# Hybrid attention, convolution and expert layers, then modulated window-attention blocks

A Trainium2 kernel in Tile, and a series of changes to it. Each change is traced through the code, then its result is given.

The kernel keeps the activations feature-major in `hA` and runs `block1` (attention and convolution mixers, a gated feed-forward layer, routed experts), then two modulated blocks with `na` and `wa` attention. Weights stream through `unit`, which loads a `raw` tile and splits it into a rounded part and a remainder in `F32R` for the matmuls. The modulation vectors come from generators that `fill` advances in steps between other work: each strip is reduced over features, copied to `ev` and written to the DRAM tile `md` by DMAs on the gpsimd queue. `mod_cols` reads `md[i]` back, adds the bias, transposes it and stores it in `self.mod[:, i]`, which `mcol` hands to `modulated` and `ffn2`. The framework derives the waits between engines from tile accesses, and the tiles of one tag take its `bufs` slots in the order in which the code first writes them.

## The inputs

The reference program's inputs, by name, type and shape:

~~~text
x: float32 [1, 256, 1024]
meta_tokens: float32 [16, 1024]
emb_ln_g: float32 [1024]
emb_ln_b: float32 [1024]
rel_bias: float32 [32, 8]
w_in: float32 [2, 1024, 3840]
conv_dw: float32 [2, 31, 512]
conv_b: float32 [2, 512]
conv_ln_g: float32 [2, 512]
conv_ln_b: float32 [2, 512]
sinks: float32 [2, 8]
w_attn_proj: float32 [2, 512, 1024]
w_conv_proj: float32 [2, 512, 1024]
w_out: float32 [2, 1024, 1024]
ln1_g: float32 [2, 1024]
ln1_b: float32 [2, 1024]
ffn_w_gate: float32 [1, 1024, 2816]
ffn_w_up: float32 [1, 1024, 2816]
ffn_w_down: float32 [1, 2816, 1024]
router: float32 [1, 1024, 8]
moe_w_gate: float32 [1, 8, 1024, 1408]
moe_w_up: float32 [1, 8, 1024, 1408]
moe_w_down: float32 [1, 8, 1408, 1024]
ln2_g: float32 [2, 1024]
ln2_b: float32 [2, 1024]
c_2: float32 [1, 1024]
ctx_2: float32 [1, 256, 1024]
c_ctx_2: float32 [1024]
w_mod_2: float32 [2, 1024, 9216]
b_mod_2: float32 [2, 9216]
ln_g_2: float32 [2, 3, 1024]
ln_b_2: float32 [2, 3, 1024]
ffn_w_in_2: float32 [2, 2, 1024, 5632]
ffn_w_out_2: float32 [2, 2, 2816, 1024]
na_w_qkv_2: float32 [1, 1024, 3072]
na_w_o_2: float32 [1, 1024, 1024]
na_rpb_2: float32 [1, 16, 15, 31]
wa_w_qkv_2: float32 [1, 1024, 1536]
wa_w_o_2: float32 [1, 1024, 1024]
wa_sinks_2: float32 [1, 16]
~~~

## The kernel

This version passes the check below. Parts that the changes do not touch are left out, as marked.

~~~python
import functools
import itertools
import math
from contextlib import ExitStack, contextmanager, nullcontext
import numpy as np
import concourse.bass as bass
import concourse.tile as tile
from concourse import mybir
from concourse._compat import with_exitstack
from concourse.masks import make_identity
F32 = mybir.dt.float32
F32R = mybir.dt.float32r
U32 = mybir.dt.uint32
I32 = mybir.dt.int32
AF = mybir.ActivationFunctionType
OP = mybir.AluOpType
PSUM = bass.MemoryType.PSUM
AX = mybir.AxisListType.X
P = 128
D = 1024
KD = D // P
SEQ = 256
N_META = 16
L = N_META + SEQ
CTX = 256
W2 = SEQ + CTX
LAT, CT = N_META, L
WID = 2 * L
NH1, NKV1 = 8, 2
NH2, NKV2 = 16, 4
HD = 64
WINDOW = 128
CONV_CH = 512
KC = CONV_CH // P
CONV_W = 31
PAD = CONV_W - 1
N_BUCKETS = 32
D_FF = 2816
NE = 8
D_EXP = 1408
GRID_W = 64
NA_KH, NA_KW = 8, 16
NA_ROWS = 7
HURRY = 600
FIRST = {mybir.EngineType.PE, mybir.EngineType.DVE, mybir.EngineType.Activation, mybir.EngineType.Pool}
PAR = [("emb_ln_g", D), ("emb_ln_b", D), ("ln1_g", 2 * D), ("ln1_b", 2 * D), ("ln2_g", 2 * D), ("ln2_b", 2 * D),
       ("conv_b", 2 * CONV_CH), ("conv_ln_g", 2 * CONV_CH), ("conv_ln_b", 2 * CONV_CH), ("c_2", D), ("c_ctx_2", D),
       ("ln_g_2", 6 * D), ("ln_b_2", 6 * D)]
ALPHA = 4 ** 0.25
EPS = 1e-5
FFN_RES = 0.5
NEG = -1e30
NMOD = 9
WB = L + P
TOK1 = [(0, 16), (16, 128), (144, 128)]
TOK2 = [(0, 128), (128, 128)]
PARTS = [(0, 8), (8, 8), (16, 6)]
PARTS2 = [(0, 6), (6, 6), (12, 4), (16, 6)]
def shape_constants():
# ... lines 60 to 81 left out
    c["mask2"] = np.tile(col, (1, 6))
# ... lines 83 to 108 left out
def halves(n):
    return [(0, SEQ), (SEQ, CTX)] if n == W2 else [(0, n)]
class Net:
    def __init__(self, ctx, tc, a):
        self.tc, self.nc, self.a = tc, tc.nc, a
        self.cp = ctx.enter_context(tc.tile_pool(name="const", bufs=1))
        self.raws = ctx.enter_context(tc.tile_pool(name="raws", bufs=1))
        self.wp = ctx.enter_context(tc.tile_pool(name="weights", bufs=1))
        self.ps = ctx.enter_context(tc.tile_pool(name="psum", bufs=2, space=PSUM))
# ... lines 118 to 123 left out
    def pool(self, name, **kw):
        return self.tc.tile_pool(name=name, bufs=1, reuse_waits="tile", **kw)
    @contextmanager
    def weights(self, parts):
        with ExitStack() as es:
            if parts > 2:
                wx = es.enter_context(self.pool("wx"))
                self.turns = itertools.cycle([(self.wp, 2), (wx, parts - 2)] + [(self.wp, 2)] * (parts == 3))
            else:
                self.turns = itertools.cycle([(self.wp, 2)])
            yield
    def unit(self, src, kc, ncol):
        nc = self.nc
        raw = self.raws.tile([P, kc, ncol], F32, name="raw", tag="raw", bufs=4)
        nc.sync.dma_start(out=raw, in_=src)
        wp, bufs = next(self.turns)
        w = wp.tile([P, 2, kc, ncol], F32R, name="wt", tag="wt", bufs=bufs)
        nc.scalar.activation(w[:, 0], raw, AF.Copy)
        nc.vector.tensor_sub(w[:, 1], raw, w[:, 0])
        return w[:, 0], w[:, 1]
    def wslice(self, w, k0, kc, c0, n):
        return w[k0 * P:(k0 + kc) * P, c0:c0 + n].rearrange("(k p) n -> p k n", p=P)
    def mm_ps(self):
        return self.pm.tile([P, 512], F32, name="mm", tag="mm", bufs=self.nmm)
    def tr_ps(self):
        return self.ps.tile([P, 512], F32, name="tr", tag="tr", bufs=2)
    def x_ps(self, tag, bufs=1):
        return self.px.tile([P, 512], F32, name=tag, tag=tag, bufs=bufs)
    def back_ps(self):
        return self.x_ps(*next(self.backs)) if self.backs else self.tr_ps()
    def s_ps(self):
        return self.x_ps("sc", self.nsc)
    def pv_ps(self):
        return self.x_ps("pv", self.npv)
    def wm_ps(self):
        return self.x_ps("wm")
    @contextmanager
    def main_banks(self, n):
        self.nmm = n
        with self.pool(f"mm{n}", space=PSUM) as self.pm:
            yield
    @contextmanager
    def banks(self, name):
        with self.pool(name, space=PSUM) as self.px:
            yield
# ... lines 169 to 194 left out
    def stats(self, src, n, f):
        st = self.ln.tile([P, 2, 6], F32, name="st", tag="st", bufs=4)
        for i in range(f // 512):
            self.nc.vector.bn_stats(out=st[:n, i], in_=src(i))
        return st
    def moments(self, st, n, f):
        nc = self.nc
        mv = self.ln.tile([P, 3], F32, name="mv", tag="mv", bufs=4)
# ... lines 203 to 205 left out
        return mv
    def center(self, xt, mv, n, f):
        nc = self.nc
        nc.vector.tensor_scalar(xt[:n, :f], xt[:n, :f], mv[:n, 0:1], mv[:n, 2:3],
                                op0=OP.subtract, op1=OP.mult)
    def to_tokens(self, r, cols, n, kc):
        nc = self.nc
        xt = self.ln.tile([P, kc * P], F32, name="xt", tag="xt", bufs=self.xtb)
# ... lines 214 to 223 left out
    def to_features(self, xs, toks, kc, evac, later=None):
        b0 = toks[0][0]
        tot = toks[-1][0] + toks[-1][1] - b0
        held = []
        for k in range(kc):
            if tot > 256 or k % 2 == 0:
                pt = self.back_ps()
            o = 256 * (k % 2) if tot <= 256 else 0
            for (t0, n), xt in zip(toks, xs):
                self.nc.tensor.transpose(pt[:, o + t0 - b0:o + t0 - b0 + n], xt[:n, k * P:(k + 1) * P],
                                         self.ident[:n, :n])
            evac(k, pt[:, o:o + tot])
            if later:
                held.append((k, pt[:, o:o + tot]))
                while len(held) > self.lag or k == kc - 1 and held:
                    later(*held.pop(0))
    def norm(self, r, c0, toks, evac, kc=KD):
        xs = []
        for t0, n in toks:
            xs.append(self.to_tokens(r, c0 + t0, n, kc))
        self.to_features(xs, toks, kc, *(evac if isinstance(evac, tuple) else (evac,)))
        return xs
    def affine_out(self, g, b, ga, ba, u, ra, c0, n):
        nc = self.nc
        sl = slice(c0, c0 + n)
        def evac(k, pt):
            t = self.ln.tile([P, 272], F32, name="ut", tag="ut", bufs=2)[:, :n]
            nc.scalar.activation(t, pt, AF.Identity, scale=g[:, k:k + 1], bias=b[:, k:k + 1])
            nc.vector.tensor_copy(u[0][:, k, sl], t)
            nc.vector.tensor_sub(u[1][:, k, sl], t, u[0][:, k, sl])
        def later(k, pt):
            if k % 3 == 2:
                nc.vector.tensor_scalar(ra[:, k, sl], pt, ga[:, k:k + 1], ba[:, k:k + 1], op0=OP.mult, op1=OP.add)
            else:
                nc.scalar.activation(ra[:, k, sl], pt, AF.Identity, scale=ga[:, k:k + 1], bias=ba[:, k:k + 1])
        return (evac, later) if ra is not None else evac
    def consts(self):
        self.ident = self.cp.tile([P, P], F32, name="ident")
        make_identity(self.nc, self.ident)
        self.mhalf = self.cp.tile([P, 1], F32, name="mhalf")
        self.nc.vector.memset(self.mhalf, -0.5)
    def params(self):
# ... lines 266 to 270 left out
        self.cols = cp.tile([P, n], F32, name="cols")
        self.colsA = cp.tile([P, n], F32, name="colsA")
        nc.sync.dma_start(out=self.cols, in_=a["par"])
        self.sk1 = cp.tile([P, 2, NH1], F32, name="sk1")
        nc.scalar.dma_start(out=self.sk1.rearrange("p a b -> p (a b)"),
                            in_=bass.AP(tensor=a["sinks"].tensor, offset=a["sinks"].offset, ap=[[0, P], [1, 16]]))
        self.sk2 = cp.tile([P, NH2], F32, name="sk2")
        nc.scalar.dma_start(out=self.sk2,
                            in_=bass.AP(tensor=a["wa_sinks_2"].tensor, offset=a["wa_sinks_2"].offset, ap=[[0, P], [1, 16]]))
    def scaled_params(self, pool):
        nc, a = self.nc, self.a
        hc = self.cp.tile([P, 2, 2, KC], F32, name="hc")
        self.half = hc
        for i in range(2):
            for j, nm in enumerate(("conv_ln_g", "conv_ln_b")):
                nc.vector.tensor_scalar(hc[:, i, j], self.col(nm, 4 * i, 4), 0.5, None, op0=OP.mult)
        self.dw = pool.tile([P, 2, KC, CONV_W], F32, name="dw")
        dw = self.dw.rearrange("p i k j -> p (i k j)")
        nc.sync.dma_start(out=dw, in_=a["taps"])
        nc.vector.tensor_scalar(dw, dw, 0.5, None, op0=OP.mult)
    def col(self, name, i=0, n=KD, scaled=False):
        c = self.at[name] + i
        return (self.colsA if scaled else self.cols)[:, c:c + n]
    def silu_c(self):
        nc, cp, tc = self.nc, self.cp, self.tc
        s = cp.tile([P, KD, 32], F32, name="csilu")
        nc.vector.memset(s, 0.0)
        for t, nm in enumerate(("c_2", "c_ctx_2")):
            th = cp.tile([P, KD], F32, name=f"ct{t}")
            nc.scalar.activation(th, self.col(nm), AF.Tanh, scale=0.5)
            nc.vector.scalar_tensor_tensor(th, th, 1.0, self.col(nm), op0=OP.add, op1=OP.mult)
            nc.vector.tensor_scalar(s[:, :, t], th, 0.5, None, op0=OP.mult)
        self.mod = cp.tile([P, 2, 2, NMOD * KD], F32, name="mod")
        self.csilu = s
        self.md = tc.dram_tile([2, 2, NMOD * D], F32, name="md")
    def modulation(self, pool, i):
        nc, a, md, s = self.nc, self.a, self.md, self.csilu
        QW = 1536
        for qd in range(NMOD * D // QW):
            pt = self.wm_ps()
            for k in range(KD):
                raw = pool.tile([P, QW], F32, name="wm", tag="wm", bufs=self.nwm)
                nc.sync.dma_start(out=raw, in_=a["w_mod_2"][i, k * P:(k + 1) * P, qd * QW:(qd + 1) * QW])
                for j in range(4):
                    nc.tensor.matmul(pt[32 * j:32 * j + 32, :384], s[:, k, :], raw[:, j * 384:(j + 1) * 384],
                                     start=k == 0, stop=k == KD - 1, tile_position=(0, 32 * j))
                if k < KD - 1:
                    yield
            ev = pool.tile([P, 384], F32, name="wme", tag="wme", bufs=2)
            nc.scalar.activation(ev, pt[:, :384], AF.Copy)
            for t in range(2):
                with self.tc.issue_after(self.bias_read.ins) if qd + 6 * i < 4 else nullcontext():
                    nc.gpsimd.dma_start(out=md[i, t, qd * QW:(qd + 1) * QW].rearrange("(j n) -> j n", j=4),
                                        in_=ev[t:P:32])
            yield
    def mod_cols(self, pool, i):
        nc, a, md = self.nc, self.a, self.md
        rows = pool.tile([P, D], F32, name="mrow", tag="xt", bufs=self.xtb)
        rows = rows[:72, :3 * P].rearrange("r (t c) -> r t c", c=P)
        nc.gpsimd.dma_start(out=rows[:, 0:2], in_=md[i].rearrange("t (r c) -> r t c", c=P))
        nc.gpsimd.dma_start(out=rows[:, 2], in_=a["b_mod_2"][i].rearrange("(r c) -> r c", c=P))
        pt = self.tr_ps()
        for t in range(2):
            nc.vector.tensor_add(rows[:, t], rows[:, t], rows[:, 2])
            nc.tensor.transpose(pt[:, t * P:t * P + 72], rows[:, t], self.ident[:72, :72])
        for t in range(2):
            nc.vector.tensor_copy(self.mod[:, i, t], pt[:, t * P:t * P + 72])
    mods = None
    def fill(self, n=1):
        for _ in range(n):
            if self.mods is not None and next(self.mods, self) is self:
                self.mods = None
    def mcol(self, i, t, j):
        return self.mod[:, i, t, j * KD:(j + 1) * KD]
    def modulated(self, i, t, js, g, b, nm):
        nc = self.nc
        G = self.cp.tile([P, KD], F32, name=f"G{nm}")
        B = self.cp.tile([P, KD], F32, name=f"B{nm}")
        sh, sc = self.mcol(i, t, js), self.mcol(i, t, js + 1)
        if g is None:
            nc.vector.tensor_scalar(G, sc, 1.0, None, op0=OP.add)
            return G, sh
        nc.vector.scalar_tensor_tensor(G, sc, 1.0, g, op0=OP.add, op1=OP.mult)
        nc.vector.scalar_tensor_tensor(B, sc, 1.0, b, op0=OP.add, op1=OP.mult)
        nc.vector.tensor_add(B, B, sh)
        return G, B
    def bias1_in(self, bp):
        nc, a = self.nc, self.a
        self.bias_in = []
        for nm, src, shape in (("oh", "onehot", [N_BUCKETS, WB]), ("rb", "rel_bias", [N_BUCKETS, NH1]),
                               ("mask1", "mask1", [P, 432])):
            t = bp.tile(shape, F32, name=nm)
            nc.scalar.dma_start(out=t, in_=a[src])
            self.bias_in.append(t)
    def bias1(self, pool, bp):
        nc, a, tc = self.nc, self.a, self.tc
        oh, rb, mask = self.bias_in
        B = pool.tile([P, NH1, 432], F32, name="bias1")
        pt = self.tr_ps()
        nc.tensor.matmul(pt[:NH1, :WB], rb, oh, start=True, stop=True)
        fr = bp.tile([NH1, WB], F32, name="fr")
        nc.vector.tensor_copy(fr, pt[:NH1, :WB])
        fd = tc.dram_tile([NH1, P, WB], F32, name="fd")
        nc.gpsimd.dma_start(out=fd, in_=fr.unsqueeze(1).to_broadcast([NH1, P, WB]))
        tiles = ((0, 16, L - 1, 16), (16, 144, L - 1 - 16, P), (160, 272, L - 1 - 144, P))
        for b0, n, x0, rows in tiles:
            self.bias_read = nc.gpsimd.dma_start(out=B[:rows, :, b0:b0 + n],
                                                 in_=bass.AP(tensor=fd.tensor, offset=fd.offset + x0,
                                                             ap=[[WB - 1, rows], [P * WB, NH1], [1, n]]))
        for b0, n, x0, rows in tiles:
            m = mask[:rows, b0:b0 + n].unsqueeze(1).to_broadcast([rows, NH1, n])
            nc.gpsimd.tensor_add(B[:rows, :, b0:b0 + n], B[:rows, :, b0:b0 + n], m)
        return B
    def embed(self):
        nc, a = self.nc, self.a
        xs = []
        x = a["x"].rearrange("b (t p) d -> p (b t) d", p=P)
        for i, (t0, n) in enumerate(TOK1):
            xt = self.ln.tile([P, D], F32, name="xt", tag="xt", bufs=self.xtb)
            nc.sync.dma_start(out=xt[:n], in_=a["meta_tokens"] if i == 0 else x[:, i - 1])
            xs.append(xt)
            if i == 0:
                self.params()
        todo = []
        for (t0, n), xt in zip(TOK1, xs):
            mv = self.moments(self.stats(lambda i: xt[:n, i * 512:(i + 1) * 512], n, D), n, D)
            todo.append((xt, mv, n, D))
            if len(todo) > 1:
                self.center(*todo.pop(0))
        nc.vector.tensor_scalar(self.colsA, self.cols, ALPHA, None, op0=OP.mult)
        self.center(*todo.pop(0))
        return xs
    def attention1(self, i, pool, q, kT, vtok, B, o):
        nc = self.nc
        tiles = [(0, 16, 16, 0), (16, 128, 144, 16), (144, 128, 272, 160)]
        for q0, n, nk, b0 in tiles[i:]:
            for g in range(NKV1):
                S, m, rs = [], pool.tile([P, 4], F32, name="m1", tag="m1", bufs=2), \
                    pool.tile([P, 8], F32, name="rs1", tag="rs1", bufs=2)
                for hh in range(4):
# ... lines 411 to 416 left out
                    sb = pool.tile([P, L], F32, name="sb", tag="sb", bufs=6)
# ... lines 418 to 436 left out
                PTm = pool.tile([16, 4, P], F32, name="ptm", tag="ptm", bufs=2)
                nc.vector.tensor_copy(PTm[:, :, :n], pm[:16].rearrange("p (h q) -> p h q", h=4)[:, :, :n])
                if nch:
                    for hh in range(4):
# ... lines 441 to 444 left out
                        PTb = pool.tile([P, 2, P], F32, name="ptb", tag="ptb", bufs=4)
# ... lines 446 to 459 left out
    def mixer1(self, i, pool, hA, u, B):
# ... lines 461 to 465 left out
        kT = pool.tile([P, 2, L], F32, name="kT", tag="kT")
        vT = pool.tile([P, L], F32, name="vT", tag="vT")
        vtok = pool.tile([P, 3, P], F32, name="vtok", tag="vtok")
# ... lines 469 to 480 left out
        hp = pool.tile([P, KC, PAD + L], F32, name="hp", tag="hp")
        nc.vector.memset(hp[:, :, 0:PAD], 0.0)
        for c in range(2):
            def val_evac(m, pt):
                nc.scalar.activation(hp[:, 2 * c + m, PAD:], pt, AF.Copy)
            def gate_evac(m, pt):
                th = pool.tile([P, L], F32, name="th", tag="th", bufs=2)
# ... lines 488 to 493 left out
        def q_evac(m, pt):
            nc.scalar.activation(q[:, m, c0:c0 + n], pt, AF.Copy, scale=HD ** -0.5)
# ... lines 496 to 498 left out
        gt = [pool.tile([P, KD, L], F32, name=f"gt{s}", tag=f"gt{s}") for s in range(2)]
        for s in range(2):
            def g_evac(m, pt):
                nc.scalar.activation(gt[s][:, m, c0:c0 + n], pt, AF.Tanh, scale=0.5)
# ... lines 503 to 511 left out
        def conv_evac(k, pt):
            th = pool.tile([P, L], F32, name="th", tag="th", bufs=2)[:, :n]
            y = pool.tile([P, L], F32, name="cy", tag="cy", bufs=2)[:, :n]
# ... lines 515 to 521 left out
        def pa_evac(m, pt):
            g = gt[0][:, m, c0:c0 + n]
            nc.vector.scalar_tensor_tensor(g, g, 1.0, pt, op0=OP.add, op1=OP.mult)
# ... lines 525 to 531 left out
        def r_evac(m, pt):
            r = hA[:, m, c0:c0 + n]
            nc.vector.tensor_add(r, r, pt)
        self.linear(a["w_out"][i], 0, D, mix, c0, n, r_evac)
    def swiglu(self, pool, wa, ca, wv, cv, wd, u, c0, n, out_evac, parts=PARTS, scale_by=None, hbufs=10):
        nc = self.nc
        for pi, (f0, fn) in enumerate(parts):
            hid = []
            for c in range(0, fn, 2):
# ... lines 541 to 543 left out
                for m in range(m2):
                    pa = self.prod(ua, m, u, c0, n, KD)
                    pv = self.prod(uv, m, u, c0, n, KD)
                    t = pool.tile([P, n], F32, name="sl", tag="sl", bufs=2)
# ... lines 548 to 551 left out
                    hh = pool.tile([P, 1, n], F32R, name="hh", tag="hh", bufs=hbufs)
                    hl = pool.tile([P, 1, n], F32R, name="hl", tag="hl", bufs=hbufs)
# ... lines 554 to 565 left out
    def add_evac(self, hA, c0, n):
        def f(pi, m, pt):
            r = hA[:, m, c0:c0 + n]
            self.nc.vector.tensor_add(r, r, pt)
        return f
    def route(self, pool, rp, h32):
        nc, a = self.nc, self.a
        rt = rp.tile([P, KD, NE], F32, name="rt")
        nc.scalar.dma_start(out=rt, in_=a["router"][0].rearrange("(k p) e -> p k e", p=P))
        tri = rp.tile([P, 2 * P], F32, name="tri")
        nc.scalar.dma_start(out=tri, in_=a["tri"])
        self.slots = pool.tile([P, 2, P], F32, name="slots")
# ... lines 578 to 580 left out
        NX = NE + 3
        wgt = pool.tile([P, 2, NX], F32, name="wgt")
        msk = rp.tile([P, 2, NE], F32, name="msk")
        lg = rp.tile([P, 2, NE], F32, name="lg")
        mx = rp.tile([P, 2, 8], F32, name="mx")
        mi = rp.tile([P, 2, 8], U32, name="mi")
        fi = rp.tile([P, 2, 2], F32, name="fi")
        g = rp.tile([P, 2, 4], F32, name="g")
        tw = rp.tile([P, 2, 2, NE], F32, name="tw")
# ... lines 590 to 592 left out
        lt = pool.tile([P, 512], F32, name="lt", tag="sl", bufs=2)[:NE, :SEQ]
# ... lines 594 to 613 left out
        pos = pool.tile([P, 2, NX], F32, name="pos")
# ... lines 615 to 625 left out
        ov = rp.tile([P, NE], F32, name="ov")
        rank = rp.tile([P, NE], F32, name="rank")
        sel = rp.tile([P, 4, NE], F32, name="sel")
        big = rp.tile([P, NE, NE], F32, name="big")
# ... lines 630 to 636 left out
        for x in (pos, wgt):
            pr = rp.tile([P, 2, 3, NE], F32, name="pr", tag="pr", bufs=2)
# ... lines 639 to 641 left out
        ix = rp.tile([P, 4], F32, name="ix")
# ... lines 643 to 645 left out
        over = pool.tile([1, 4], I32, name="over")
        nc.vector.tensor_copy(over, ix[0:1])
        return pos, wgt, over
    def moe(self, pool, xs, h32, hA):
        nc = self.nc
        rows = []
        for j, nm in enumerate(("ln1_g", "ln1_b")):
            ap = self.a[nm]
            rows.append(pool.tile([P, D], F32, name=f"r{nm}", tag=f"y{j}", bufs=2))
# ... lines 655 to 657 left out
        xh = pool.tile([P, 2, D], F32R, name="xh")
        xl = pool.tile([P, 2, D], F32R, name="xl")
# ... lines 660 to 663 left out
        self.identr = pool.tile([P, P], F32R, name="identr")
        nc.vector.tensor_copy(self.identr, self.ident)
        args = (pool, pos, wgt, xh, xl)
        es = [nc.values_load(over[0:1, j:j + 1], engines=[mybir.EngineType.SP], min_val=0, max_val=NE - 1)
              for j in range(3)]
        n = nc.values_load(over[0:1, 3:4], min_val=0, max_val=3)
        runs = [[(e, 0), (e + 1, 0)] for e in range(0, NE, 2)] + [[(NE, P), (NE + 1, P)]]
        cur, late = self.dispatch(*args, runs[0]), None
        for j in range(NE // 2):
# ... lines 673 to 679 left out
            if j == 2:
# ... lines 681 to 691 left out
    def dispatch(self, pool, pos, wgt, xh, xl, todo):
        nc = self.nc
        perm = pool.tile([P, 2, 2, P], F32R, name="perm", tag="perm", bufs=2)
        permT = pool.tile([P, 2, SEQ], F32R, name="permT", tag="permT", bufs=2)
        ws = pool.tile([P, 2], F32, name="ws", tag="ws", bufs=2)
        for i in range(2):
            e, s0 = todo[min(i, len(todo) - 1)]
            for t in range(2):
                nc.vector.tensor_scalar(perm[:, t, i], self.slots[:, s0 // P], pos[:, t, e:e + 1], None,
                                        op0=OP.is_equal)
        c0 = CT if todo[0][0] in (0, 4) else LAT
        u = [x[:, :, c0:c0 + 2 * P] for x in self.V]
        for k in range(0, KD, 2):
            for i, x in enumerate((xh, xl)):
                pt = self.x_ps("ga", 2)
                for j in range(2):
                    for t in range(2):
                        nc.tensor.matmul(pt[:, j * SEQ:(j + 1) * SEQ], x[:, t, (k + j) * P:(k + j + 1) * P],
                                         perm[:, t].rearrange("p e s -> p (e s)"), start=t == 0, stop=t == 1)
                dst, src = u[i][:, k:k + 2], pt.rearrange("p (k s) -> p k s", k=2)
                if i:
                    nc.vector.tensor_copy(dst, src)
                else:
                    nc.scalar.activation(dst, src, AF.Copy)
        pw = self.x_ps("ga", 2)
        for i, (e, s0) in enumerate(todo):
            for t in range(2):
                nc.tensor.matmul(pw[:, i:i + 1], perm[:, t, i].bitcast(F32), wgt[:, t, e:e + 1],
                                 start=t == 0, stop=t == 1)
        nc.vector.tensor_copy(ws[:, :len(todo)], pw[:, :len(todo)])
        for i in range(len(todo)):
            pt = self.px.tile([P, SEQ], F32R, name="trr", tag="ga", bufs=2)
            for t in range(2):
                nc.tensor.transpose(pt[:, t * P:(t + 1) * P], perm[:, t, i], self.identr)
            nc.scalar.activation(permT[:, i], pt.bitcast(F32), AF.Copy)
        return u, permT, ws
    def expert(self, pool, e, cur, s, late):
# ... lines 729 to 731 left out
        hT = [pool.tile([P, D_EXP // P, P], F32R, name=f"hT{i}", tag=f"hT{i}") for i in range(2)]
        for c in range(0, D_EXP, 512):
# ... lines 734 to 739 left out
            t = pool.tile([P, 512], F32, name="sl", tag="sl", bufs=2)
# ... lines 741 to 747 left out
        y = [pool.tile([P, D], F32R, name=f"y{i}", tag=f"y{i}", bufs=2) for i in range(2)]
# ... lines 749 to 766 left out
    def by_slots(self, w, e, uh, ul, kc, c, cn, pt):
        nc = self.nc
        for k0 in range(0, kc, 4):
            kn = min(4, kc - k0)
            src = w[0, bass.ds(e, 1), k0 * P:(k0 + kn) * P, c:c + cn].rearrange("e (k p) n -> p (e k) n", p=P)
            hi, lo = self.unit(src, kn, cn)
            for k in range(kn):
                first, last = k0 + k == 0, k0 + k == kc - 1
                nc.tensor.matmul(pt[:, :cn], uh[:, k0 + k], hi[:, k], start=first, stop=False)
                nc.tensor.matmul(pt[:, :cn], ul[:, k0 + k], hi[:, k], start=False, stop=False)
                nc.tensor.matmul(pt[:, :cn], uh[:, k0 + k], lo[:, k], start=False, stop=last)
    def ffn2(self, i, j, hA, n, after, order=(0, 1)):
        nc, a = self.nc, self.a
        w, wd = a["ffn_w_in_2"][i, j], a["ffn_w_out_2"][i, j]
        gs = halves(n)
        gates = []
        for t in range(len(gs)):
            g = self.cp.tile([P, KD], F32, name=f"fg{i}{j}{t}")
            nc.vector.tensor_scalar(g, self.mcol(i, t, 2 + 6 * j), FFN_RES, None, op0=OP.mult)
            gates.append(g)
        def evac(m, pt, g):
            for t, (c0, cn) in enumerate(gs):
                if g[0] <= c0 < g[0] + g[1]:
                    r = hA[:, m, c0:c0 + cn]
                    nc.vector.scalar_tensor_tensor(r, pt[:, c0 - g[0]:c0 - g[0] + cn], gates[t][:, m:m + 1], r,
                                                   op0=OP.mult, op1=OP.add)
        def up(hid, ua, uv, g):
            sl = slice(g[0], g[0] + g[1])
            for m in range(2):
                pa = self.prod(ua, m, self.U, *g, KD)
                pv = self.prod(uv, m, self.U, *g, KD)
                t = pool.tile([P, n], F32, name="sl", tag="sl", bufs=2)[:, :g[1]]
                nc.scalar.activation(t, pa, AF.Silu)
                nc.vector.tensor_mul(t, t, pv)
                self.split(t, hid[m][0][:, sl], hid[m][1][:, sl])
        def down(hid, wt, c, g):
            for m in range(wt[0].shape[-1] // P):
                pt = self.mm_ps()[:, :g[1]]
                for k, (hh, hl) in enumerate(hid):
                    self.mm3(pt, wt[0][:, k, m * P:(m + 1) * P], wt[1][:, k, m * P:(m + 1) * P],
                             hh[:, g[0]:g[0] + g[1]], hl[:, g[0]:g[0] + g[1]], k == 0, k == len(hid) - 1)
                evac(c // P + m, pt, g)
        with self.pool("ffn") as pool:
            for pi, (f0, fn) in enumerate(PARTS2):
                hid = [[pool.tile([P, n], F32R, name=nm, tag=nm, bufs=8) for nm in ("hh", "hl")] for _ in range(fn)]
                todo = []
                for c in range(0, fn, 2):
                    ua = self.unit(self.wslice(w, 0, KD, (f0 + c) * P, 256), KD, 256)
                    uv = self.unit(self.wslice(w, 0, KD, D_FF + (f0 + c) * P, 256), KD, 256)
                    todo.append((c, ua, uv))
                    if pi == c == 0 and len(gs) == 2:
                        continue
                    for g in ([gs[x] for x in order] if len(todo) == 2 else [(0, n)]):
                        for c_, ua, uv in todo:
                            up(hid[c_:c_ + 2], ua, uv, g)
                    todo = []
                if pi < len(PARTS2) - 1 or len(gs) == 1:
                    for c in range(0, D, 256):
                        down(hid, self.unit(self.wslice(wd, f0, fn, c, 256), fn, 256), c, (0, n))
                else:
                    wts = [(c, self.unit(self.wslice(wd, f0, fn, c, 256), fn, 256)) for c in range(0, D, 256)]
                    for gi, g in enumerate(gs):
                        for c, wt in wts:
                            down(hid, wt, c, g)
                        after(gi)
    def ln2(self, i, j, hA, nxt):
        g, b = self.col("ln_g_2", (3 * i + j) * KD), self.col("ln_b_2", (3 * i + j) * KD)
        ga, ba = (self.col(nm, (3 * i + j) * KD, scaled=True) for nm in ("ln_g_2", "ln_b_2"))
        def f(t):
            G, B = self.modulated(nxt[0], t, nxt[1], g, b, f"{i}{j}{t}")
            c0 = t * SEQ
            self.norm(hA, c0, TOK2, self.affine_out(G, B, ga, ba, self.U, hA, c0, SEQ))
        return f
    def stack_q(self, dst, src, scale=1.0):
        nc = self.nc
        nc.scalar.activation(dst[0:HD], src, AF.Copy, scale=scale)
        nc.vector.scalar_tensor_tensor(dst[HD:P], src, scale, dst[0:HD], op0=OP.mult, op1=OP.subtract)
    def stack_k(self, kh, kl, src):
# ... lines 845 to 849 left out
    def scores(self, pool, it):
# ... lines 851 to 856 left out
        st = pool.tile([P, 4], F32, name="st4", tag="st4", bufs=6)
# ... lines 858 to 867 left out
        Pt = pool.tile([P, 512], F32, name="Pt", tag="Pt", bufs=5)
# ... lines 869 to 892 left out
    def attend(self, pool, items, fill):
        n = len(items)
        Pt = {}
        for i in range(n + 5):
# ... lines 897 to 900 left out
            if 0 <= i - 3 < n:
                it = items[i - 3]
                if it["t"] == 0:
                    PT = pool.tile([P, 4, SEQ], F32, name="PT", tag="PT", bufs=2)
# ... lines 905 to 912 left out
            if i < n - 1:
                fill(i)
    def mixer_out(self, i, w_o, hA, n, after):
        nc = self.nc
        def evac(m, pt, g):
            for t, (c0, cn) in enumerate(halves(n)):
                if g[0] <= c0 < g[0] + g[1]:
                    r = hA[:, m, c0:c0 + cn]
                    nc.vector.scalar_tensor_tensor(r, pt[:, c0 - g[0]:c0 - g[0] + cn], self.mcol(i, t, 5)[:, m:m + 1], r,
                                                   op0=OP.mult, op1=OP.add)
        wts = [(c, self.unit(self.wslice(w_o, 0, KD, c, 256), KD, 256)) for c in range(0, D, 256)]
        for gi, g in enumerate(halves(n)):
            for c, wt in wts:
                for m in range(2):
                    evac(c // P + m, self.prod(wt, m, self.U, *g, KD), g)
            after(gi)
    def na_bias(self, pool):
        nc, a = self.nc, self.a
        self.rp = self.tc.dram_tile([NH2 * NA_ROWS, GRID_W, P], F32, name="rp")
        r = pool.tile([NH2 * NA_ROWS, P], F32, name="rpr")
        nc.vector.memset(r, 0.0)
        src = a["na_rpb_2"][0]
        for h in range(NH2):
            nc.sync.dma_start(out=r[h * NA_ROWS:(h + 1) * NA_ROWS, 48:48 + 2 * NA_KW - 1],
                              in_=src[h, NA_KH - 4:NA_KH + 3])
        nc.gpsimd.dma_start(out=self.rp, in_=r.unsqueeze(1).to_broadcast([NH2 * NA_ROWS, GRID_W, P]))
    def ahead(self, n):
        return self.tc.high_priority(offset=n) if n else nullcontext()
    def interleave(self, gens, length):
        left = [length] * len(gens)
        def need(j):
            for g in gens[:j + 1]:
                for _ in g:
                    pass
        def fill(j, rest):
            if j < len(gens):
                n = -(-left[j] // rest)
                left[j] -= n
                for _ in itertools.islice(gens[j], n):
                    pass
# ... lines 953 to 980 left out
    def na(self, i):
# ... lines 982 to 984 left out
        with self.pool("na") as pool, self.tc.manual_schedule(engines={mybir.EngineType.PE}):
            mask = pool.tile([P, 384], F32, name="mask2")
            nc.gpsimd.dma_start(out=mask, in_=a["mask2"])
            o32 = pool.tile([P, 6, W2], F32, name="o32")
# ... lines 989 to 991 left out
            def products(g4):
                gs = halves(W2) if g4 == 0 else [(0, W2)]
                st[g4] = hs = [[pool.tile([P, W2], F32R, name=nm, tag=nm, bufs=6) for nm in ("qst", "khh", "kll")]
                               for _ in range(4)]
                vt = pool.tile([P, 4, 256], F32, name="v2", tag="v2", bufs=2)
# ... lines 997 to 1000 left out
                        def q_evac(pt):
                            with self.ahead(HURRY if cn < W2 and c0 == 0 else 0):
                                for s in range(2):
                                    self.stack_q(hs[2 * m + s][0][:, c0:c0 + cn], pt[s * HD:(s + 1) * HD], -HD ** -0.5)
# ... lines 1005 to 1020 left out
            def bias(h):
                hk = pool.tile([P, 384], F32, name="hk2", tag="hk2", bufs=4)
# ... lines 1023 to 1069 left out
    def wa(self, i):
        nc, a = self.nc, self.a
        w = a["wa_w_qkv_2"][0]
        DQ, DKV = NH2 * HD, NKV2 * HD
        with self.pool("wa") as pool, self.tc.manual_schedule(engines={mybir.EngineType.PE}):
            rope = pool.tile([P, 2 * SEQ], F32, name="rope")
            rot = pool.tile([P, P], F32, name="rot")
            mask = pool.tile([P, 2, W2], F32, name="mask3")
# ... lines 1078 to 1080 left out
            nsk = pool.tile([P, NH2], F32, name="nsk")
            nc.vector.tensor_scalar(nsk, self.sk2, -1.0, None, op0=OP.mult)
            vt = pool.tile([P, 4, DKV], F32, name="v3")
            o32 = pool.tile([P, 6, SEQ], F32, name="o33")
            khs = [[pool.tile([P, W2], F32R, name=f"{nm}{kv}") for nm in ("kh", "kl")] for kv in range(NKV2)]
            def roped(pt, scale, put):
                x = pool.tile([P, SEQ], F32, name="rx", tag="rx", bufs=3)
# ... lines 1088 to 1092 left out
                y = pool.tile([P, SEQ], F32, name="ry", tag="ry", bufs=2)
# ... lines 1094 to 1110 left out
                        def put(x, c0=c0, cn=cn, m=m):
                            for s in range(2):
                                kh, kl = (z[:, c0:c0 + cn] for z in khs[2 * m + s])
                                self.stack_k(kh, kl, x[s * HD:(s + 1) * HD])
# ... lines 1115 to 1120 left out
            def queries(g4):
# ... lines 1122 to 1124 left out
                for m in range(2):
                    def put(x):
                        for s in range(2):
                            q = pool.tile([P, SEQ], F32R, name="qst", tag="qst", bufs=8)
# ... lines 1129 to 1166 left out
    def final(self, hA, out):
# ... lines 1168 to 1170 left out
        for nm in ("ln_g_2", "ln_b_2"):
            t = self.ln.tile([P, D], F32, name=f"row_{nm}")
# ... lines 1173 to 1183 left out
        for t0, pts, mv in todo:
            xt = self.ln.tile([P, D], F32, name="xt", tag="xt", bufs=self.xtb)
            for h in range(2):
                sl = slice(512 * h, 512 * h + 512)
                nc.vector.scalar_tensor_tensor(xt[:, sl], pts[h], mv[:, 0:1], gb[0][:, sl], op0=OP.subtract, op1=OP.mult)
                nc.vector.scalar_tensor_tensor(xt[:, sl], xt[:, sl], mv[:, 2:3], gb[1][:, sl], op0=OP.mult, op1=OP.add)
                nc.sync.dma_start(out=out[0, t0:t0 + P, sl], in_=xt[:, sl])
    def run(self, out):
        a = self.a
        self.consts()
        with ExitStack() as es:
            hA = self.block1(es)
            h2 = hA[:, :, LAT:LAT + W2]
            self.xtb = 3
            self.U = [x[:, :, LAT:LAT + W2] for x in self.V]
            with self.ffn_phase(4):
                g, b, ga, ba = self.ln_cols("ln2", 1)
                G, B = self.modulated(0, 0, 0, g, b, "in0")
                self.norm(h2, 0, TOK2, self.affine_out(G, B, ga, ba, self.U, h2, 0, SEQ))
                self.ffn2(0, 0, h2, W2, self.ln2(0, 0, h2, (0, 3)), order=(1, 0))
            self.nsc, self.npv, self.norm_eng = 3, 1, self.nc.vector
            with self.weights(2), self.main_banks(2), self.banks("pn"):
                self.na(0)
            with self.ffn_phase(4):
                self.mixer_out(0, a["na_w_o_2"][0], h2, W2, self.ln2(0, 1, h2, (0, 6)))
                self.ffn2(0, 1, h2, W2, self.ln2(0, 2, h2, (1, 0)))
                self.ffn2(1, 0, h2, W2, self.ln2(1, 0, h2, (1, 3)))
            with self.weights(2), self.main_banks(2), self.banks("pw"):
                self.wa(1)
            with self.ffn_phase(4):
                self.mixer_out(1, a["wa_w_o_2"][0], h2, SEQ, self.ln2(1, 1, h2, (1, 6)))
                self.ffn2(1, 1, h2, SEQ, lambda t: None)
                self.final(h2, out)
    @contextmanager
    def ffn_phase(self, parts):
        with self.weights(parts), self.main_banks(3), self.banks("pf"), self.pool("ln2", side="right") as self.ln:
            self.lag, self.backs = 4, itertools.repeat(("tb", 3))
            yield
            self.lag, self.backs = 0, None
    def block1(self, es):
        nc, a = self.nc, self.a
        self.act = es.enter_context(self.pool("act", side="right"))
        hA = self.act.tile([P, KD, WID], F32, name="hA")
        u = self.V = [self.act.tile([P, KD, WID], F32R, name=f"u{s}") for s in range(2)]
        with ExitStack() as e1:
            e1.enter_context(self.main_banks(2))
            with ExitStack() as e2:
                e2.enter_context(self.banks("px1"))
                self.backs, self.lag = itertools.cycle([("sc", 2), ("sc", 2), ("pv", 1)]), 1
                bpool = e2.enter_context(self.pool("bias", side="right"))
                mp = e2.enter_context(self.pool("modw", side="right"))
                with self.weights(2):
                    with self.pool("ln") as self.ln:
                        with self.pool("bprep", side="right") as bp, self.tc.manual_schedule(engines=FIRST):
                            self.bias1_in(bp)
                            xs = self.embed()
                            self.to_features(xs, TOK1, KD, *self.affine_out(*self.ln_cols("emb_ln", 0), u, hA, 0, L))
                            self.scaled_params(bpool)
                            self.silu_c()
                            B = self.bias1(bpool, bp)
                        self.mods = itertools.chain(self.modulation(mp, 0), self.modulation(mp, 1))
                    with self.pool("mix1") as pool, self.pool("lnc") as self.ln:
                        self.mixer1(0, pool, hA, u, B)
                with self.weights(3):
                    with self.pool("ln") as self.ln:
                        self.norm(hA, 0, TOK1, self.affine_out(*self.ln_cols("ln1", 0), u, hA, 0, L))
                    self.fill(4)
                    with self.pool("ffn1") as pool:
                        self.swiglu(pool, a["ffn_w_gate"][0], 0, a["ffn_w_up"][0], 0, a["ffn_w_down"][0],
                                    u, 0, L, self.add_evac(hA, 0, L))
                with self.weights(2):
                    with self.pool("ln") as self.ln:
                        self.norm(hA, 0, TOK1, self.affine_out(*self.ln_cols("ln2", 0), u, hA, 0, L))
                        self.mod_cols(self.ln, 0)
                    self.fill(4)
                    with self.pool("mix1") as pool, self.pool("lnc") as self.ln:
                        self.mixer1(1, pool, hA, u, B)
                self.fill(96)
            self.backs = itertools.cycle([("pg", 1), ("pu", 1), ("ga", 2), ("ga", 2)])
            g, b, ga, ba = self.ln_cols("ln1", 1)
            with self.weights(3), self.pool("moe") as pool, self.banks("pm"):
                h32 = hA[:, :, CT:CT + SEQ]
                def h_evac(k, pt):
                    nc.vector.tensor_scalar(h32[:, k], pt, g[:, k:k + 1], b[:, k:k + 1],
                                            op0=OP.mult, op1=OP.add)
                    nc.scalar.activation(hA[:, k, LAT:CT], pt, AF.Identity, scale=ga[:, k:k + 1],
                                         bias=ba[:, k:k + 1])
                self.xtb = 2
                with self.pool("ln", side="right") as self.ln:
                    xs = self.norm(hA, LAT, TOK2, h_evac)
                    self.backs, self.lag = None, 0
                    self.moe(pool, xs, h32, hA)
        return hA
    def enter_ctx(self, hA):
        nc = self.nc
        ctxp = self.a["ctx_2"].rearrange("b (t p) d -> p (b t) d", p=P)
        xs = []
        for t in range(2):
            xt = self.ln.tile([P, D], F32, name="xc", tag="xt", bufs=self.xtb)
            nc.sync.dma_start(out=xt, in_=ctxp[:, t])
            xs.append(xt)
        G, B = self.modulated(0, 1, 0, None, None, "in1")
        ev = self.affine_out(G, B, None, None, self.V, None, CT, CTX)
        def later(k, pt):
            nc.scalar.activation(hA[:, k, CT:CT + CTX], pt, AF.Copy, scale=ALPHA)
        self.to_features(xs, TOK2, KD, ev, later)
        self.mod_cols(self.ln, 1)
    def ln_cols(self, nm, i):
        return [self.col(f"{nm}_{x}", i * KD, scaled=sc) for sc in (False, True) for x in ("g", "b")]
@with_exitstack
def kernel_body(ctx: ExitStack, tc: tile.TileContext, a, out):
    Net(ctx, tc, a).run(out)
_INS = ["x", "meta_tokens", "rel_bias", "w_in",
        "sinks", "w_attn_proj", "w_conv_proj", "w_out", "ln1_g", "ln1_b", "ffn_w_gate", "ffn_w_up", "ffn_w_down",
        "router", "moe_w_gate", "moe_w_up", "moe_w_down", "ctx_2", "w_mod_2",
        "b_mod_2", "ln_g_2", "ln_b_2", "ffn_w_in_2", "ffn_w_out_2", "na_w_qkv_2", "na_w_o_2", "na_rpb_2",
        "wa_w_qkv_2", "wa_w_o_2", "wa_sinks_2"]
def kernel(**inputs):
    import concourse.bacc as _bacc
    from concourse.bass_utils import run_bass_kernel_spmd as _run
    nc = _bacc.Bacc("TRN2", target_bir_lowering=False, num_devices=1)
    arrays, args = {}, {}
    for name in _INS:
        arr = np.ascontiguousarray(inputs[name])
        arrays[f"in_{name}_dram"] = arr
        args[name] = nc.dram_tensor(f"in_{name}_dram", arr.shape, mybir.dt.from_np(arr.dtype),
# ... lines 1310 to 1312 left out
    for name, arr in laid.items():
        arrays[f"in_{name}_dram"] = arr = np.ascontiguousarray(arr)
        args[name] = nc.dram_tensor(f"in_{name}_dram", arr.shape, mybir.dt.from_np(arr.dtype),
                                    kind="ExternalInput").ap()
    for name, arr in shape_constants().items():
        arrays[f"const_{name}_dram"] = arr
        args[name] = nc.dram_tensor(f"const_{name}_dram", arr.shape, mybir.dt.from_np(arr.dtype),
                                    kind="ExternalInput").ap()
    out = nc.dram_tensor("out_0_dram", (1, SEQ, D), F32, kind="ExternalOutput").ap()
# ... lines 1322 to 1326 left out
~~~

## The check

Each version is built for the chip and then run in the instruction-level simulator with its race detector on. The run must end, and the outputs must be finite and agree with the reference within bounds. A version can fail by a data race (a PSUM bank conflict among them), a semaphore race, a deadlock, NaN or inf, wrong values, a read of memory that it has not written, or a refusal by the build. The simulator fills memory that was never written with NaN and refuses most reads of bytes that still belong to an earlier tile. Tile gives a tile its slot at its first write; tiles of one tag take their slots in the order in which the code first writes them, while other ready work may be reordered; a deadlock over slots is found when the kernel is built.

## Change 1, to the kernel above

~~~diff
--- before.py
+++ after.py
@@ -302,6 +302,10 @@
             nc.vector.tensor_scalar(s[:, :, t], th, 0.5, None, op0=OP.mult)
         self.mod = cp.tile([P, 2, 2, NMOD * KD], F32, name="mod")
         self.csilu = s
+        self.unit2 = cp.tile([P, 2, 32], F32, name="unit2")
+        nc.vector.memset(self.unit2, 0.0)
+        for t in range(2):
+            nc.vector.memset(self.unit2[:, t, t:t + 1], 1.0)
         self.md = tc.dram_tile([2, 2, NMOD * D], F32, name="md")
     def modulation(self, pool, i):
         nc, a, md, s = self.nc, self.a, self.md, self.csilu
@@ -322,6 +326,33 @@
                 with self.tc.issue_after(self.bias_read.ins) if qd + 6 * i < 4 else nullcontext():
                     nc.gpsimd.dma_start(out=md[i, t, qd * QW:(qd + 1) * QW].rearrange("(j n) -> j n", j=4),
                                         in_=ev[t:P:32])
+            yield
+    def modulation_by_rows(self, i, q0, q1):
+        nc, a, md = self.nc, self.a, self.md
+        QW = 512
+        for qd in range(q0, q1):
+            acc = self.ln.tile([P, D], F32, name="macc", tag="xt", bufs=self.xtb).rearrange("p (t n) -> p t n", t=2)
+            for k0 in range(0, KD, 4):
+                raw = self.raws.tile([P, 4, QW], F32, name="raw", tag="raw", bufs=4)
+                nc.sync.dma_start(out=raw, in_=self.wslice(a["w_mod_2"][i], 4 * (k0 // 4), 4, qd * QW, QW))
+                for k in range(4):
+                    for t in range(2):
+                        c = self.csilu[:, k0 + k, t:t + 1]
+                        if k0 + k == 0:
+                            nc.vector.tensor_scalar(acc[:, t], raw[:, k], c, None, op0=OP.mult)
+                        else:
+                            nc.vector.scalar_tensor_tensor(acc[:, t], raw[:, k], c, acc[:, t], op0=OP.mult, op1=OP.add)
+                if k0 == 0:
+                    yield
+            pt = self.tr_ps()
+            for t in range(2):
+                for j in range(4):
+                    nc.tensor.matmul(pt[32 * j:32 * j + 32, :P], self.unit2[:, t], acc[:, t, j * P:(j + 1) * P],
+                                     start=t == 0, stop=t == 1, tile_position=(0, 32 * j))
+            ev = self.ln.tile([P, 272], F32, name="mev", tag="ut", bufs=2)[:, :P]
+            nc.scalar.activation(ev, pt[:, :P], AF.Copy)
+            for t in range(2):
+                nc.gpsimd.dma_start(out=md[i, t, qd * QW:(qd + 1) * QW].rearrange("(j n) -> j n", j=4), in_=ev[t:P:32])
             yield
     def mod_cols(self, pool, i):
         nc, a, md = self.nc, self.a, self.md
@@ -677,6 +708,7 @@
             cur = nxt
             if j == 1:
                 self.na_bias(pool)
+                self.mod_cols(self.ln, 0)
             if j == 2:
                 self.enter_ctx(hA)
         cur = self.dispatch(*args, runs[-1])
@@ -820,11 +852,15 @@
                         for c_, ua, uv in todo:
                             up(hid[c_:c_ + 2], ua, uv, g)
                     todo = []
+                    self.fill()
                 if pi < len(PARTS2) - 1 or len(gs) == 1:
                     for c in range(0, D, 256):
                         down(hid, self.unit(self.wslice(wd, f0, fn, c, 256), fn, 256), c, (0, n))
+                        self.fill()
                 else:
                     wts = [(c, self.unit(self.wslice(wd, f0, fn, c, 256), fn, 256)) for c in range(0, D, 256)]
+                    if i == 0 and j == 1:
+                        self.mod_cols(self.ln, 1)
                     for gi, g in enumerate(gs):
                         for c, wt in wts:
                             down(hid, wt, c, g)
@@ -1200,12 +1236,14 @@
                 g, b, ga, ba = self.ln_cols("ln2", 1)
                 G, B = self.modulated(0, 0, 0, g, b, "in0")
                 self.norm(h2, 0, TOK2, self.affine_out(G, B, ga, ba, self.U, h2, 0, SEQ))
+                self.mods = self.modulation_by_rows(1, 0, 9)
                 self.ffn2(0, 0, h2, W2, self.ln2(0, 0, h2, (0, 3)), order=(1, 0))
             self.nsc, self.npv, self.norm_eng = 3, 1, self.nc.vector
             with self.weights(2), self.main_banks(2), self.banks("pn"):
                 self.na(0)
             with self.ffn_phase(4):
                 self.mixer_out(0, a["na_w_o_2"][0], h2, W2, self.ln2(0, 1, h2, (0, 6)))
+                self.mods = self.modulation_by_rows(1, 9, 18)
                 self.ffn2(0, 1, h2, W2, self.ln2(0, 2, h2, (1, 0)))
                 self.ffn2(1, 0, h2, W2, self.ln2(1, 0, h2, (1, 3)))
             with self.weights(2), self.main_banks(2), self.banks("pw"):
@@ -1254,7 +1292,6 @@
                 with self.weights(2):
                     with self.pool("ln") as self.ln:
                         self.norm(hA, 0, TOK1, self.affine_out(*self.ln_cols("ln2", 0), u, hA, 0, L))
-                        self.mod_cols(self.ln, 0)
                     self.fill(4)
                     with self.pool("mix1") as pool, self.pool("lnc") as self.ln:
                         self.mixer1(1, pool, hA, u, B)
@@ -1287,7 +1324,6 @@
         def later(k, pt):
             nc.scalar.activation(hA[:, k, CT:CT + CTX], pt, AF.Copy, scale=ALPHA)
         self.to_features(xs, TOK2, KD, ev, later)
-        self.mod_cols(self.ln, 1)
     def ln_cols(self, nm, i):
         return [self.col(f"{nm}_{x}", i * KD, scaled=sc) for sc in (False, True) for x in ("g", "b")]
 @with_exitstack
~~~

The change adds `modulation_by_rows`, which recomputes `md[1]` on the vector engine from `fill` calls inside `ffn2`, and moves both `mod_cols` calls later. Two things are to be checked: whether the `fill` calls before `mod_cols(self.ln, 1)` complete every row of `md[1]`, and whether the `xt`, `ut` and `raw` slots taken by `modulation_by_rows` and the moved `mod_cols` calls are free when first written.

`modulation_by_rows(1, 0, 9)` covers nine strips of 512 columns and yields twice per strip, so 18 `next` calls do its work. In `ffn2` with `n` equal to `W2`, `PARTS2` gives 3 + 3 + 2 + 3 = 11 turns of `c`. The `continue` at `pi == c == 0` skips one `fill`, and the first three parts add four each beside `down`: 22 calls. Each of the two `ffn2` calls with `i` = 0 thus exhausts its generator, and in the second all 22 stand above `self.mod_cols(self.ln, 1)`. Together 18 × 512 = 9216 columns cover `md[1]`, and the first reader of `self.mod[:, 1]` is the `after(gi)` below that line.

In `ffn_phase`, tag `xt` has three slots. A `macc` ends at its strip's matmuls, before `mrow` and before the tiles of `after`. A `mev` ends at its two DMAs and a `raw`, 4 × 512 floats like the 8 × 256 of `unit`, at the vector products, so no holder waits for its successor. In `moe`, `dispatch` takes its tokens from `xh` and `xl`, so the `xs` slots can pass to `mrow`. `self.fill(96)` has completed `md[0]` by then, and `enter_ctx` reads `self.mod[:, 0]` only at `j == 2`.

Verdict: it passes the check.

Result: the version passed the check.

## Change 2, on top of change 1

~~~diff
--- before.py
+++ after.py
@@ -302,10 +302,6 @@
             nc.vector.tensor_scalar(s[:, :, t], th, 0.5, None, op0=OP.mult)
         self.mod = cp.tile([P, 2, 2, NMOD * KD], F32, name="mod")
         self.csilu = s
-        self.unit2 = cp.tile([P, 2, 32], F32, name="unit2")
-        nc.vector.memset(self.unit2, 0.0)
-        for t in range(2):
-            nc.vector.memset(self.unit2[:, t, t:t + 1], 1.0)
         self.md = tc.dram_tile([2, 2, NMOD * D], F32, name="md")
     def modulation(self, pool, i):
         nc, a, md, s = self.nc, self.a, self.md, self.csilu
@@ -323,9 +319,7 @@
             ev = pool.tile([P, 384], F32, name="wme", tag="wme", bufs=2)
             nc.scalar.activation(ev, pt[:, :384], AF.Copy)
             for t in range(2):
-                with self.tc.issue_after(self.bias_read.ins) if qd + 6 * i < 4 else nullcontext():
-                    nc.gpsimd.dma_start(out=md[i, t, qd * QW:(qd + 1) * QW].rearrange("(j n) -> j n", j=4),
-                                        in_=ev[t:P:32])
+                nc.gpsimd.dma_start(out=md[i, t, qd * QW:(qd + 1) * QW].rearrange("(j n) -> j n", j=4), in_=ev[t:P:32])
             yield
     def modulation_by_rows(self, i, q0, q1):
         nc, a, md = self.nc, self.a, self.md
@@ -708,7 +702,6 @@
             cur = nxt
             if j == 1:
                 self.na_bias(pool)
-                self.mod_cols(self.ln, 0)
             if j == 2:
                 self.enter_ctx(hA)
         cur = self.dispatch(*args, runs[-1])
@@ -852,15 +845,11 @@
                         for c_, ua, uv in todo:
                             up(hid[c_:c_ + 2], ua, uv, g)
                     todo = []
-                    self.fill()
                 if pi < len(PARTS2) - 1 or len(gs) == 1:
                     for c in range(0, D, 256):
                         down(hid, self.unit(self.wslice(wd, f0, fn, c, 256), fn, 256), c, (0, n))
-                        self.fill()
                 else:
                     wts = [(c, self.unit(self.wslice(wd, f0, fn, c, 256), fn, 256)) for c in range(0, D, 256)]
-                    if i == 0 and j == 1:
-                        self.mod_cols(self.ln, 1)
                     for gi, g in enumerate(gs):
                         for c, wt in wts:
                             down(hid, wt, c, g)
@@ -1236,14 +1225,12 @@
                 g, b, ga, ba = self.ln_cols("ln2", 1)
                 G, B = self.modulated(0, 0, 0, g, b, "in0")
                 self.norm(h2, 0, TOK2, self.affine_out(G, B, ga, ba, self.U, h2, 0, SEQ))
-                self.mods = self.modulation_by_rows(1, 0, 9)
                 self.ffn2(0, 0, h2, W2, self.ln2(0, 0, h2, (0, 3)), order=(1, 0))
             self.nsc, self.npv, self.norm_eng = 3, 1, self.nc.vector
             with self.weights(2), self.main_banks(2), self.banks("pn"):
                 self.na(0)
             with self.ffn_phase(4):
                 self.mixer_out(0, a["na_w_o_2"][0], h2, W2, self.ln2(0, 1, h2, (0, 6)))
-                self.mods = self.modulation_by_rows(1, 9, 18)
                 self.ffn2(0, 1, h2, W2, self.ln2(0, 2, h2, (1, 0)))
                 self.ffn2(1, 0, h2, W2, self.ln2(1, 0, h2, (1, 3)))
             with self.weights(2), self.main_banks(2), self.banks("pw"):
@@ -1292,6 +1279,7 @@
                 with self.weights(2):
                     with self.pool("ln") as self.ln:
                         self.norm(hA, 0, TOK1, self.affine_out(*self.ln_cols("ln2", 0), u, hA, 0, L))
+                        self.mod_cols(self.ln, 0)
                     self.fill(4)
                     with self.pool("mix1") as pool, self.pool("lnc") as self.ln:
                         self.mixer1(1, pool, hA, u, B)
@@ -1324,6 +1312,7 @@
         def later(k, pt):
             nc.scalar.activation(hA[:, k, CT:CT + CTX], pt, AF.Copy, scale=ALPHA)
         self.to_features(xs, TOK2, KD, ev, later)
+        self.mod_cols(self.ln, 1)
     def ln_cols(self, nm, i):
         return [self.col(f"{nm}_{x}", i * KD, scaled=sc) for sc in (False, True) for x in ("g", "b")]
 @with_exitstack
~~~

The change returns both `mod_cols` calls to their earlier places, drops `unit2` and the calls of `modulation_by_rows`, and issues the `md` writes without `issue_after`. Two things are to be checked: whether the gpsimd queue can be ordered without deadlock once the `md` writes have no edge to `bias_read`, and whether no code that still runs reads `self.unit2`.

The Trainium skill's DMA page puts a DMA's semaphore wait on the issuing sequencer, so a gpsimd DMA whose data is late holds back those behind it. An `md` write waits for `ev`, which waits for 8 × 4 matmuls on `csilu` and the `wm` loads. The bias reads wait for `fd`, hence for `fr`, `rb` and `oh`. Neither chain contains an access of the other, and `modw` is opened before `bprep` and stays open beside it, so its tiles take no bytes from that pool. The slot edges point backwards: the third `wme` tile waits for the first one's DMAs. An instruction is placed after its producers, so an `md` write placed ahead of a bias read already has its matmuls ahead of every reader of `B`. No circle closes in either order.

`self.unit2` is read by one matmul in `modulation_by_rows`. Both calls of that generator are deleted from `run`, so its body never starts. `self.mods` holds the chain of two `modulation` generators, 2 × 6 × 8 = 96 steps, and its `fill` calls and both `mod_cols` calls stand on the lines of the kernel at the top.

Verdict: it passes the check.

Result: the version passed the check.

## Change 3, on top of change 1

~~~diff
--- before.py
+++ after.py
@@ -852,15 +852,11 @@
                         for c_, ua, uv in todo:
                             up(hid[c_:c_ + 2], ua, uv, g)
                     todo = []
-                    self.fill()
                 if pi < len(PARTS2) - 1 or len(gs) == 1:
                     for c in range(0, D, 256):
                         down(hid, self.unit(self.wslice(wd, f0, fn, c, 256), fn, 256), c, (0, n))
-                        self.fill()
                 else:
                     wts = [(c, self.unit(self.wslice(wd, f0, fn, c, 256), fn, 256)) for c in range(0, D, 256)]
-                    if i == 0 and j == 1:
-                        self.mod_cols(self.ln, 1)
                     for gi, g in enumerate(gs):
                         for c, wt in wts:
                             down(hid, wt, c, g)
@@ -1279,9 +1275,9 @@
                             self.scaled_params(bpool)
                             self.silu_c()
                             B = self.bias1(bpool, bp)
-                        self.mods = itertools.chain(self.modulation(mp, 0), self.modulation(mp, 1))
                     with self.pool("mix1") as pool, self.pool("lnc") as self.ln:
                         self.mixer1(0, pool, hA, u, B)
+                self.mods = self.modulation(mp, 0)
                 with self.weights(3):
                     with self.pool("ln") as self.ln:
                         self.norm(hA, 0, TOK1, self.affine_out(*self.ln_cols("ln1", 0), u, hA, 0, L))
~~~

The change removes the `fill` calls and `mod_cols(self.ln, 1)` from `ffn2`, drops `modulation(mp, 1)`, and starts `modulation(mp, 0)` after the first `mixer1`. Two things are to be checked: whether all of `md[0]` is written before `mod_cols(self.ln, 0)` in `moe`, and whether `self.mod[:, 1]` is written before `modulated` and `ffn2` read it through `mcol`.

`modulation(mp, 0)` makes 9216 / 1536 = 6 turns of `qd`, each with seven yields under `if k < KD - 1:` and one after its two DMAs, so 48 `next` calls write all of `md[0]`. `self.fill(96)` follows the second `mixer1` inside `e2`, where `mp` and the `px1` banks are open, and `moe` comes after it. `self.mod_cols(self.ln, 0)` therefore reads a complete `md[0]` and fills `self.mod[:, 0]`.

`mod_cols` writes one half, `self.mod[:, i]`, per call. The call with 1 stood in `ffn2`; the diff deletes it, and `enter_ctx` ends at `to_features`. `self.ffn2(0, 1, h2, W2, self.ln2(0, 2, h2, (1, 0)))` still reaches `after(gi)`, whose `modulated` with `i` = 1 and `js` = 0 reads `self.mcol(i, t, js + 1)` in `scalar_tensor_tensor`. Those columns hold nothing written.

`md[1]` is a second fault: `modulation(mp, 1)` is gone, and the `fill` calls that advanced `modulation_by_rows` are deleted. It is not met, because its reader went with the same `mod_cols` line. The unwritten half of `self.mod` is read instead.

Verdict: it reads memory that it has not written, or goes out of bounds.

Result: the version read memory that it had not written, or went out of bounds.

~~~text
RuntimeError: Attempt to read data for sbuf tensor mod_234 (id: 40) accessed memory that's uninitialized
~~~

## Change 4, on top of change 1

This one passes the check and is taken as given; later changes start from it.

~~~diff
--- before.py
+++ after.py
@@ -323,9 +323,7 @@
             ev = pool.tile([P, 384], F32, name="wme", tag="wme", bufs=2)
             nc.scalar.activation(ev, pt[:, :384], AF.Copy)
             for t in range(2):
-                with self.tc.issue_after(self.bias_read.ins) if qd + 6 * i < 4 else nullcontext():
-                    nc.gpsimd.dma_start(out=md[i, t, qd * QW:(qd + 1) * QW].rearrange("(j n) -> j n", j=4),
-                                        in_=ev[t:P:32])
+                nc.gpsimd.dma_start(out=md[i, t, qd * QW:(qd + 1) * QW].rearrange("(j n) -> j n", j=4), in_=ev[t:P:32])
             yield
     def modulation_by_rows(self, i, q0, q1):
         nc, a, md = self.nc, self.a, self.md
@@ -393,25 +391,28 @@
             t = bp.tile(shape, F32, name=nm)
             nc.scalar.dma_start(out=t, in_=a[src])
             self.bias_in.append(t)
-    def bias1(self, pool, bp):
-        nc, a, tc = self.nc, self.a, self.tc
-        oh, rb, mask = self.bias_in
-        B = pool.tile([P, NH1, 432], F32, name="bias1")
+    def bias1_rows(self, bp):
+        nc = self.nc
+        oh, rb, _ = self.bias_in
         pt = self.tr_ps()
         nc.tensor.matmul(pt[:NH1, :WB], rb, oh, start=True, stop=True)
-        fr = bp.tile([NH1, WB], F32, name="fr")
-        nc.vector.tensor_copy(fr, pt[:NH1, :WB])
-        fd = tc.dram_tile([NH1, P, WB], F32, name="fd")
-        nc.gpsimd.dma_start(out=fd, in_=fr.unsqueeze(1).to_broadcast([NH1, P, WB]))
+        self.fr = bp.tile([NH1, WB], F32, name="fr")
+        nc.vector.tensor_copy(self.fr, pt[:NH1, :WB])
+    def bias1(self, B):
+        nc = self.nc
+        mask = self.bias_in[2]
+        fd = self.tc.dram_tile([NH1, P, WB], F32, name="fd")
+        nc.gpsimd.dma_start(out=fd, in_=self.fr.unsqueeze(1).to_broadcast([NH1, P, WB]))
+        yield
         tiles = ((0, 16, L - 1, 16), (16, 144, L - 1 - 16, P), (160, 272, L - 1 - 144, P))
         for b0, n, x0, rows in tiles:
-            self.bias_read = nc.gpsimd.dma_start(out=B[:rows, :, b0:b0 + n],
-                                                 in_=bass.AP(tensor=fd.tensor, offset=fd.offset + x0,
-                                                             ap=[[WB - 1, rows], [P * WB, NH1], [1, n]]))
+            nc.sync.dma_start(out=B[:rows, :, b0:b0 + n],
+                                in_=bass.AP(tensor=fd.tensor, offset=fd.offset + x0,
+                                            ap=[[WB - 1, rows], [P * WB, NH1], [1, n]]))
         for b0, n, x0, rows in tiles:
             m = mask[:rows, b0:b0 + n].unsqueeze(1).to_broadcast([rows, NH1, n])
             nc.gpsimd.tensor_add(B[:rows, :, b0:b0 + n], B[:rows, :, b0:b0 + n], m)
-        return B
+        yield
     def embed(self):
         nc, a = self.nc, self.a
         xs = []
@@ -1269,19 +1270,21 @@
                 e2.enter_context(self.banks("px1"))
                 self.backs, self.lag = itertools.cycle([("sc", 2), ("sc", 2), ("pv", 1)]), 1
                 bpool = e2.enter_context(self.pool("bias", side="right"))
-                mp = e2.enter_context(self.pool("modw", side="right"))
-                with self.weights(2):
+                B = bpool.tile([P, NH1, 432], F32, name="bias1")
+                with self.weights(2), self.pool("bprep", side="right") as bp:
                     with self.pool("ln") as self.ln:
-                        with self.pool("bprep", side="right") as bp, self.tc.manual_schedule(engines=FIRST):
+                        with self.tc.manual_schedule(engines=FIRST):
                             self.bias1_in(bp)
                             xs = self.embed()
+                            self.bias1_rows(bp)
                             self.to_features(xs, TOK1, KD, *self.affine_out(*self.ln_cols("emb_ln", 0), u, hA, 0, L))
                             self.scaled_params(bpool)
                             self.silu_c()
-                            B = self.bias1(bpool, bp)
-                        self.mods = itertools.chain(self.modulation(mp, 0), self.modulation(mp, 1))
+                    self.mods = self.bias1(B)
                     with self.pool("mix1") as pool, self.pool("lnc") as self.ln:
                         self.mixer1(0, pool, hA, u, B)
+                mp = e2.enter_context(self.pool("modw", side="right"))
+                self.mods = self.modulation(mp, 0)
                 with self.weights(3):
                     with self.pool("ln") as self.ln:
                         self.norm(hA, 0, TOK1, self.affine_out(*self.ln_cols("ln1", 0), u, hA, 0, L))
~~~

## Change 5, on top of change 4

~~~diff
--- before.py
+++ after.py
@@ -853,15 +853,11 @@
                         for c_, ua, uv in todo:
                             up(hid[c_:c_ + 2], ua, uv, g)
                     todo = []
-                    self.fill()
                 if pi < len(PARTS2) - 1 or len(gs) == 1:
                     for c in range(0, D, 256):
                         down(hid, self.unit(self.wslice(wd, f0, fn, c, 256), fn, 256), c, (0, n))
-                        self.fill()
                 else:
                     wts = [(c, self.unit(self.wslice(wd, f0, fn, c, 256), fn, 256)) for c in range(0, D, 256)]
-                    if i == 0 and j == 1:
-                        self.mod_cols(self.ln, 1)
                     for gi, g in enumerate(gs):
                         for c, wt in wts:
                             down(hid, wt, c, g)
~~~

The change removes the `fill` calls and the `mod_cols(self.ln, 1)` call from `ffn2`, and leaves the `modulation_by_rows` generators assigned to `self.mods`. Two things are to be checked: whether `self.mod[:, 1]` is written before `modulated` and `ffn2` read it through `mcol`, and whether any remaining `fill` call that advances `modulation_by_rows` does so while its `self.ln` pool is open.

`self.mod` is [P, 2, 2, 72], and `mod_cols(pool, i)` copies two 72-column blocks into `self.mod[:, i, t]`. `moe` calls it with 0 under `j == 1`. The call with 1 was the line under `if i == 0 and j == 1:` in `ffn2`, which the diff deletes. The readers stay: `self.ln2(0, 2, h2, (1, 0))` runs from `after(gi)` in the last part of the second `ffn2` and calls `modulated` with `i` = 1, where `sc` is `self.mcol(i, t, js + 1)`. The next `ffn2`, with `i` = 1, reads `self.mcol(i, t, 2 + 6 * j)` for its gates. Both take columns of `self.mod[:, 1]` that hold no written value.

`self.fill(4)`, twice, and `self.fill(96)` stand in `block1`, before `run` assigns `self.modulation_by_rows(1, 0, 9)`; they serve the 48 steps of `modulation(mp, 0)`. The calls that advanced the row generators with `ln2` open were the deleted ones in `ffn2`, so a closed pool is not the fault here.

`md[1]` thereby loses its data too, a second fault, but its reader was the deleted `mod_cols` call. The vector engine meets the unwritten `self.mod[:, 1]` first.

Verdict: it reads memory that it has not written, or goes out of bounds.

Result: the version read memory that it had not written, or went out of bounds.

~~~text
RuntimeError: Attempt to read data for sbuf tensor mod_236 (id: 42) accessed memory that's uninitialized
~~~
